# A change to a kernel

A Trainium2 kernel in Tile. Each change is traced through the code before it is run; then its result is given, and at the end why.

## The inputs

From the reference program:

~~~python
D_MODEL = 1024
BATCH = 1
SEQ = 1024
DEPTH = 1
MIX_WIDTH = D_MODEL
DIFF_WIDTH = MIX_WIDTH // 2
RET_WIDTH = MIX_WIDTH - DIFF_WIDTH
N_DIFF_HEADS = 4
DIFF_V_DIM = DIFF_WIDTH // N_DIFF_HEADS
DIFF_QK_DIM = DIFF_V_DIM // 2
N_RET_HEADS = 4
RET_V_DIM = RET_WIDTH // N_RET_HEADS
RET_QK_DIM = RET_V_DIM // 2
DIFF_QK_COLS = N_DIFF_HEADS * 2 * DIFF_QK_DIM
RET_QK_COLS = N_RET_HEADS * RET_QK_DIM
SPLIT_SIZES = (DIFF_QK_COLS, DIFF_QK_COLS, DIFF_WIDTH, RET_QK_COLS, RET_QK_COLS, RET_WIDTH, RET_WIDTH)
SPLIT_POINTS = (512, 1024, 1536, 1792, 2048, 2560)
IN_COLS = 3072
ROPE_THETA = 500000.0
ROPE_FRACTION = 4
RET_THETA = 10000.0
Q_BLOCK = 128
RET_CHUNK = 128
N_KEYS = 128
N_EXPERTS = N_KEYS * N_KEYS
PEER_HEADS = 8
PEER_TOPK = 16
PEER_KEY_DIM = 256
PEER_TOKEN_BLOCK = 128
EPS = 1e-6
kernel_name = 'hybrid_diffattn_retnet_peer_encoder'
_drawn_inputs = setup_inputs
def setup_inputs(seed: int = 0) -> dict:
    key = jax.random.key(seed)
    ks = jax.random.split(key, 16)
    f32 = jnp.float32
    nrm = jax.random.normal
    x = nrm(ks[0], (BATCH, SEQ, D_MODEL), f32)
    attn_norm_g = 1.0 + 0.02 * nrm(ks[1], (DEPTH, D_MODEL), f32)
    w_in = nrm(ks[2], (DEPTH, D_MODEL, IN_COLS), f32) * D_MODEL ** -0.5
    diff_lambda = 0.1 * nrm(ks[3], (DEPTH, 4, DIFF_QK_DIM), f32)
    diff_norm_g = 1.0 + 0.02 * nrm(ks[4], (DEPTH, DIFF_V_DIM), f32)
    gammas = 1.0 - jnp.exp2(-5.0 - jnp.arange(N_RET_HEADS, dtype=f32))
    base = jnp.log(-jnp.log(gammas))
    ret_log_decay = base[None, None, :] + 0.05 * nrm(ks[5], (DEPTH, 2, N_RET_HEADS), f32)
    ret_norm_g = 1.0 + 0.02 * nrm(ks[6], (DEPTH, N_RET_HEADS, RET_V_DIM), f32)
    w_out = nrm(ks[7], (DEPTH, MIX_WIDTH, D_MODEL), f32) * MIX_WIDTH ** -0.5
    ffn_norm_g = 1.0 + 0.02 * nrm(ks[8], (DEPTH, D_MODEL), f32)
    peer_w_query = nrm(ks[9], (DEPTH, D_MODEL, PEER_HEADS * PEER_KEY_DIM), f32) * D_MODEL ** -0.5
    peer_sub_keys = nrm(ks[10], (DEPTH, PEER_HEADS, 2, N_KEYS, PEER_KEY_DIM // 2), f32) * (PEER_KEY_DIM // 2) ** -0.5
    peer_u = nrm(ks[11], (DEPTH, N_EXPERTS, D_MODEL), f32) * D_MODEL ** -0.5
    peer_v = nrm(ks[12], (DEPTH, N_EXPERTS, D_MODEL), f32) * PEER_HEADS ** -0.5
    final_norm_g = 1.0 + 0.02 * nrm(ks[13], (D_MODEL,), f32)
    return {'x': x, 'attn_norm_g': attn_norm_g, 'w_in': w_in, 'diff_lambda': diff_lambda,
            'diff_norm_g': diff_norm_g, 'ret_log_decay': ret_log_decay, 'ret_norm_g': ret_norm_g,
            'w_out': w_out, 'ffn_norm_g': ffn_norm_g, 'peer_w_query': peer_w_query,
            'peer_sub_keys': peer_sub_keys, 'peer_u': peer_u, 'peer_v': peer_v,
            'final_norm_g': final_norm_g}
def setup_inputs(seed=0):
    import zlib
    import numpy as np
    out = dict(_drawn_inputs(seed))
    spreads = {}
    factors = {'diff_lambda': 5.582,
     'diff_norm_g': 10.19,
     'ret_norm_g': 11.058,
     'ffn_norm_g': 7.558,
     'final_norm_g': 20.765}
    for name, (base, spread) in spreads.items():
        noise = np.random.default_rng([zlib.crc32(name.encode()), seed]).standard_normal(out[name].shape)
        drawn = base * np.exp(spread * noise) if base else spread * noise
        out[name] = __import__('jax').numpy.asarray(drawn.astype(out[name].dtype))
    for name, factor in factors.items():
        out[name] = (out[name] * factor).astype(out[name].dtype)
    return out
~~~

## The kernel

This version passes the check below. Parts that the changes do not touch are left out, as marked.

~~~python
import math
from contextlib import ExitStack
import numpy as np
import concourse.bass as bass
import concourse.tile as tile
from concourse import mybir
from concourse.masks import make_identity
F32 = mybir.dt.float32
F32R = mybir.dt.float32r
I32 = mybir.dt.int32
BF16 = mybir.dt.bfloat16
U32 = mybir.dt.uint32
# ... lines 13 to 15 left out
PSUM = bass.MemoryType.PSUM
DRAM = bass.MemoryType.DRAM
P = 128
D = 1024
T = 1024
NT = T // P
DC = D // P
EPS = 1e-6
LAMBDA_INIT = 0.8 - 0.6 * math.exp(-0.3 * 0)
HP = 16
# ... lines 26 to 32 stand in the diff
EARLY = 1.0
# ... lines 34 to 40 stand in the diff
    nc = tc.nc
    V, S, G, PE = nc.vector, nc.scalar, nc.gpsimd, nc.tensor
    dbg = dbg or {}
    def bc(a, shape):
        return a.to_broadcast(shape)
    def split(hi, lo, src, scale=None):
        if scale is None:
            S.activation(hi, src, AF.Copy)
            V.tensor_tensor(lo, src, hi.bitcast(F32), op=ALU.subtract)
        else:
            S.activation(hi, src, AF.Copy, scale=scale)
            V.scalar_tensor_tensor(lo, src, scale, hi.bitcast(F32), op0=ALU.mult, op1=ALU.subtract)
    def mm3(out, ah, al, bh, bl, first, last):
        PE.matmul(out, ah, bh, start=first, stop=False)
        PE.matmul(out, ah, bl, start=False, stop=False)
        PE.matmul(out, al, bh, start=False, stop=last)
    with ExitStack() as top:
        const = top.enter_context(tc.tile_pool(name="const", bufs=1))
        dram = top.enter_context(tc.tile_pool(name="dram", bufs=1, space=DRAM))
        ident = const.tile([P, P], F32, name="ident")
# ... lines 61 to 67 left out
        v_dr = dram.tile([T, 2, 512], F32, name="v_dr")
        x1_dr = [dram.tile([P, D], F32, name=f"x1_dr{t}") for t in range(NT)]
        xn_dr = [dram.tile([P, D], F32, name=f"xn_dr{t}") for t in range(NT)]
        mixp = ExitStack()
        mx = mixp.enter_context(tc.tile_pool(name="mx", bufs=1))
        mixr = mx.tile([P, NT, 512], F32, name="mixr")
        kq = {}
        def load_k(h):
            kt = pk.tile([P, 2, 2, T], F32R, name="kt")
            qt = [pk.tile([P, 2, 512], F32R, name=f"qt{g}") for g in range(2)]
            k_dr = qk_dr["dk"][h].rearrange("s (m d) t -> d m s t", m=2)
            for u in range(2):
                s = slice(64 * u, 64 * u + 64)
                for m in range(2):
                    G.dma_start(kt[s, m], k_dr[:, m])
            kq[h] = kt, qt
        def load_q(h, g):
            q_dr = qk_dr["dq"][h].rearrange("s (m d) t -> s d m t", m=2)
            for u in range(2):
                s = slice(64 * u, 64 * u + 64)
                G.dma_start(kq[h][1][g][s], q_dr[u][:, :, g * 512:g * 512 + 512])
        with ExitStack() as es:
            rps = ExitStack()
            rp = rps.enter_context(tc.tile_pool(name="rp", bufs=1, side="right"))
            pa = es.enter_context(tc.tile_pool(name="pa", bufs=1))
            pw = es.enter_context(tc.tile_pool(name="pw", bufs=2))
            ps = es.enter_context(tc.tile_pool(name="pm", bufs=1, space=PSUM))
# ... lines 95 to 102 left out
            def consts():
                for n_, w in (("cos_r", 64), ("sin_r", 64), ("cos_d", 16), ("sin_d", 16)):
                    tabs[n_] = pa.tile([P, NT, w], F32, name=n_)
# ... lines 106 to 130 left out
            ones = pa.tile([P, 1], F32, name="ones")
# ... lines 132 to 137 left out
            def rope(t, x, n, half, nm):
# ... lines 139 to 141 left out
                t1 = pw.tile([P, n, w], F32, name="t1" + nm)
                t2 = pw.tile([P, n, w], F32, name="t2" + nm)
# ... lines 144 to 146 left out
                G.tensor_tensor(t2[:, :, half:w], g[:, :, 0:half],
                                bc(sin[:, t, None, half:w], [P, n, half]), op=ALU.mult)
                V.tensor_tensor(g[:, :, 0:w], t1, t2, op=ALU.add)
            def evac(nm, t, o):
                r = rsx[:, t:t + 1]
                if nm == "rqk":
                    S.activation(rqk[t][:, 0:256], o[:, 0:256], AF.Copy, scale=r)
                    S.activation(rqk[t][:, 256:512], o[:, 256:512], AF.Copy, scale=rsx8[:, t:t + 1])
                    rope(t, rqk[t], 8, 32, "r")
                elif nm == "rv":
                    S.activation(rv[t], o, AF.Copy, scale=r)
                elif nm == "rg":
                    S.activation(mixr[:, t], o, AF.Silu, scale=r)
                elif nm == "dv":
                    vs = pw.tile([P, 2, 512], F32R, name="vs")
                    split(vs[:, 0], vs[:, 1], o, r)
                    nc.sync.dma_start(v_dr[t * P:(t + 1) * P], vs.bitcast(F32))
                else:
                    qn = pw.tile([P, 512], F32, name="qn")
                    S.activation(qn, o, AF.Copy, scale=rsx8[:, t:t + 1] if nm == "dq" else r)
                    rope(t, qn, 8, 8, "d")
                    return qn
                return None
            def heads(nm, t, qn):
                p = ps.tile([P, 4, P], F32, name="tp")
                for h in range(4):
                    PE.transpose(p[:, h, :], qn[:, h * P:(h + 1) * P], ident)
                qs = pw.tile([P, 4, 2, P], F32R, name="qs")
                split(qs[:, :, 0], qs[:, :, 1], p)
                nc.sync.dma_start(qk_dr[nm].rearrange("h s p t -> p (h s) t")[:, :, t * P:(t + 1) * P],
                                  qs.rearrange("p h s t -> p (h s) t").bitcast(F32))
            st = [rp.tile([P, 4, P], F32, name=f"st{c}") for c in range(NT)]
            def retention():
# ... lines 180 to 182 left out
                for c in range(NT):
                    kd = pw.tile([P, 4, 2, 64], F32, name="kd")
# ... lines 185 to 204 left out
                for c in range(NT):
# ... lines 206 to 229 left out
                    po = ps.tile([P, 4, P], F32, name="ro")
# ... lines 231 to 236 left out
                    ce = pw.tile([P, 4, P], F32, name="ce")
                    V.tensor_tensor(ce, po, bc(mu[:, :, None], [P, 4, P]), op=ALU.subtract)
                    sq = pw.tile([P, 4, P], F32, name="sq", bufs=1)
                    S.activation(sq, ce, AF.Square)
                    sv = pw.tile([P, 4], F32, name="sv")
                    V.reduce_sum(sv, sq, axis=AX.X)
                    rs = pw.tile([P, 4], F32, name="rs")
                    tm = pw.tile([P, 4], F32, name="tm")
                    rsqrt(rs, sv, P, tm)
                    yield
                    sg = mixr[:, c]
                    V.tensor_tensor(ce, ce, bc(rs[:, :, None], [P, 4, P]), op=ALU.mult)
                    G.tensor_tensor(sg, sg, ret_g, op=ALU.mult)
                    G.tensor_tensor(sg, sg, ce.rearrange("p h d -> p (h d)"), op=ALU.mult)
            xs = {}
            def load_x(half, squares):
                xs["h"], xs["l"] = [], []
                for c in range(DC):
                    xr = pw.tile([P, 512], F32, name="xr")
                    nc.sync.dma_start(xr, ap["xT"][c * P:(c + 1) * P, half * 512:half * 512 + 512])
                    xh = pa.tile([P, 512], F32R, name=f"xh{c}", tag=f"xh{c}")
# ... lines 258 to 273 stand in the diff
            for gi, (half, nm) in enumerate(order):
                squares = ps.tile([P, 4, P], F32, name="ro") if gi in (0, 3) else None
                xg = iter(()) if half == at_half else load_x(half, squares)
                at_half = half
                os = [ps.tile([P, 512], F32, name="om", bufs=4) for _ in range(4)]
                for c2 in range(DC // 2):
                    for _ in range(2):
                        next(xg, None)
                    wr = pw.tile([P, 2, 512], F32, name="wr")
                    nc.sync.dma_start(wr, ap["w_in"][gidx[nm], c2])
                    wh = pw.tile([P, 2, 512], F32R, name="wh", bufs=4)
                    wl = pw.tile([P, 2, 512], F32R, name="wl", bufs=4)
                    split(wh, wl, wr)
                    ks = [(k, tt) for k in range(2) for tt in range(4)]
                    if c2 == DC // 2 - 1:
                        ks = [(k, tt) for tt in range(4) for k in range(2)]
# ... lines 290 to 304 left out
                if gi == 10:
                    for _ in ret:
                        pass
                    rps.close()
                    kqs = ExitStack()
                    pk = kqs.enter_context(tc.tile_pool(name="kq", bufs=2, side="right"))
                    load_k(0)
                    load_q(0, 0)
                for tt in range(4):
                    t = 4 * half + tt
                    qn = evac(nm, t, os[tt])
                    if qn is not None:
                        late.append((nm, t, qn))
# ... lines 318 to 337 stand in the diff
            l4 = lamt.rearrange("p (a b) d -> p a b d", b=2)
            V.tensor_tensor(lpr, l4[:, :, 0, :], l4[:, :, 1, :], op=ALU.mult)
            le = pc.tile([P, 2], F32, name="le")
            V.reduce_sum(le, lpr, axis=AX.X)
            S.activation(le, le, AF.Exp)
            nlam = pc.tile([P, 1], F32, name="nlam")
            V.tensor_tensor(nlam, le[:, 1:2], le[:, 0:1], op=ALU.subtract)
            V.tensor_scalar_add(nlam, nlam, -LAMBDA_INIT)
            dg = pc.tile([P, P], F32, name="dg")
            S.dma_start(dg, bc(ap["diff_g"], [P, P]))
            V.tensor_scalar_mul(dg, dg, 1.0 - LAMBDA_INIT)
            ah = [pc.tile([P, 4, 512], F32R, name=f"ah{k}", tag=f"ah{k}") for k in range(2)]
            al = [pc.tile([P, 4, 512], F32R, name=f"al{k}", tag=f"al{k}") for k in range(2)]
            vts, rc = {}, {}
            def load_v(h):
                vts[h] = pw.tile([P, 2, NT, P], F32R, name="vt")
                for u in range(2):
                    G.dma_start(vts[h][:, u],
                                      v_dr.rearrange("(t p) s c -> p s t c", p=P)[:, u, :, h * P:(h + 1) * P])
            def scores(h, g, t, between=None):
                kt, qt = kq[h][0], kq[h][1][g]
                tk = slice(t * P, t * P + P)
                if t == 0:
# ... lines 361 to 367 stand in the diff
                            PE.matmul(pq[:, ks], qt[:, m, tk], kt[:, m, r, ks], start=r == 0, stop=r == 1)
                    mxv = pw.tile([P, 1], F32, name="mxv", bufs=6)
                    V.tensor_reduce(mxv, pq, AX.X, ALU.max, negate=True)
                    em = pe.tile([P, T], F32, name="em")
                    se = pw.tile([P, 1], F32, name="se", bufs=6)
                    S.activation(em, pq, AF.Exp, bias=mxv, accum_out=se)
                    e.append(em)
                    sm.append(se)
                    if between is not None:
                        next(between, None)
                return e, sm
            def combine(h, g, t, e, sm):
                cf = pw.tile([P, 1], F32, name="cf", bufs=4)
                V.reciprocal(rc[h, g][:, t:t + 1], sm[0])
                V.reciprocal(cf, sm[1])
                V.scalar_tensor_tensor(cf, cf, sm[0], nlam, op0=ALU.mult, op1=ALU.mult)
                if t % 2:
                    V.scalar_tensor_tensor(e[0], e[1], cf, e[0], op0=ALU.mult, op1=ALU.add)
                else:
                    S.activation(e[1], e[1], AF.Copy, scale=cf)
                    G.tensor_tensor(e[0], e[0], e[1], op=ALU.add)
                return e[0]
# ... lines 390 to 396 stand in the diff
            def values(h, out):
                vt = vts[h]
                po = ps.tile([P, 512], F32, name="avp", bufs=1)
                for j in range(NT):
                    mm3(po, vt[:, 0, j], vt[:, 1, j], ah[j // 4][:, j % 4], al[j // 4][:, j % 4],
                        j == 0, j == NT - 1)
                    if j == 3:
                        yield
                oT = pw.tile([P, 512], F32, name="oT", bufs=1)
                S.activation(oT, po, AF.Copy)
                out.append(oT)
            def norm(h, g, oT):
                p = ps.tile([P, 4, P], F32, name="avp", bufs=1)
                for t in range(4):
                    PE.transpose(p[:, t, :], oT[:, t * P:t * P + P], ident)
                at = pw.tile([P, 4, P], F32, name="at", bufs=1)
                V.tensor_tensor(at, p, bc(rc[h, g][:, :, None], [P, 4, P]), op=ALU.mult)
                sq = pw.tile([P, 4, P], F32, name="asq", bufs=1)
                S.activation(sq, at, AF.Square)
                sv = pw.tile([P, 4], F32, name="asv")
                V.reduce_sum(sv, sq, axis=AX.X)
                rs = pw.tile([P, 4], F32, name="ars")
                tm = pw.tile([P, 4], F32, name="atm")
                rsqrt(rs, sv, P, tm)
# ... lines 421 to 434 stand in the diff
                    vg = values(done[0], oT)
                if u + 2 < len(units):
                    sc[u + 2] = scores(*units[u + 2], vg)
                if vg is not None:
                    for _ in vg:
                        pass
                if 0 <= u < len(units):
                    h, g, t = units[u]
                    if g == 0 and t == 1 and h < 3:
                        load_k(h + 1)
# ... lines 445 to 456 stand in the diff
                nc.sync.dma_start(dbg["mix"][t * P:(t + 1) * P, 0:512], mixa[:, t])
                nc.sync.dma_start(dbg["mix"][t * P:(t + 1) * P, 512:1024], mixr[:, t])
        nB = len(SETS["B"])
        wB = nB * P
        px = top.enter_context(tc.tile_pool(name="px", bufs=1, side="right"))
# ... lines 462 to 467 stand in the diff
        def turned(ps, nm, i, xn, tag):
            hs = slice(i * P, i * P + P)
            for k in range(2):
                p = ps.tile([P, 4, P], F32, name=tag)
                for j in range(4):
                    PE.transpose(p[:, j, :], xn[:, (4 * k + j) * P:(4 * k + j + 1) * P], ident)
                split(nT[nm][0][:, 4 * k:4 * k + 4, hs], nT[nm][1][:, 4 * k:4 * k + 4, hs], p)
        w = (nB + 1) // 2 * P
        SEGS = [[("B", 0, w)], [("B", w, wB), ("A0", 0, P)]]
        def query(pool, ps, segs, wh, wl, tag, aside):
            n = sum(e - b for seg in segs for _, b, e in seg)
# ... lines 479 to 481 left out
            for seg in segs:
                w = sum(e - b for _, b, e in seg)
                pq = ps.tile([P, w], F32, name=tag[0], bufs=tag[1])
                o = 0
                for nm, b, e in seg:
                    for c in range(DC):
                        mm3(pq[:, o:o + e - b], wh[:, c], wl[:, c], nT[nm][0][:, c, b:e], nT[nm][1][:, c, b:e],
                            c == 0, c == DC - 1)
                    o += e - b
                if aside:
                    q = pool.tile([P, w], F32, name="pqr")
                    S.activation(q, pq, AF.Copy)
                    S.activation(qh[:, at:at + w], pq, AF.Copy)
                    G.tensor_tensor(ql[:, at:at + w], q, qh[:, at:at + w].bitcast(F32), op=ALU.subtract)
                else:
# ... lines 497 to 551 stand in the diff
                    nc.sync.dma_start(xn_dr[t], xn)
                if "x1" in dbg:
# ... lines 554 to 584 stand in the diff
            return pool.tile([P, n, 8, TOPK], F32, name=f"sel{k}")
        def chosen(sel, i, j):
            ei, ej = [o[:, i].rearrange("p h k -> p (h k)") for o in sel[:2]]
            V.scalar_tensor_tensor(idx[:, j], ei, float(P), ej, op0=ALU.mult, op1=ALU.add)
        def experts(sel, n, segs, pq_, pw, ps, wb, tags, bufs, first=None):
            iot = pw.tile([P, TOPK, TOPK], BF16, name="iot", bufs=1)
            G.iota(iot, pattern=[[1, TOPK], [0, TOPK]], base=0, channel_multiplier=0,
                   allow_small_or_imprecise_dtypes=True)
            def top16(vals, idxs, s, n, nm):
                V.max(vals[:, 0:8], s)
                V.max_index(idxs[:, 0:8], vals[:, 0:8], s)
# ... lines 596 to 606 stand in the diff
                return cs
            def choose(h, cs, ti):
                tif = pw.tile([P, n, 2, TOPK], BF16, name="tif")
                V.tensor_copy(tif.rearrange("p n a k -> p (n a k)"), ti.rearrange("p n a k -> p (n a k)"))
                bv = pw.tile([P, n, TOPK], F32, name="bv")
# ... lines 612 to 617 stand in the diff
                ex = pw.tile([P, n, TOPK], F32, name="ex")
                V.tensor_scalar(f(ex), f(bp), 72.0, 0.0, op0=ALU.subtract, op1=ALU.max)
                tw = pw.tile([P, n, TOPK], F32, name="tw")
                V.tensor_scalar(f(tw), f(r8), 1.0, 0.0, op0=ALU.subtract, op1=ALU.max)
                row = pw.tile([P, n, TOPK], BF16, name="row")
                V.tensor_tensor(f(row), f(tw), f(ex), op=ALU.add)
                tc_ = pw.tile([P, n, TOPK], F32, name="tc_")
                V.scalar_tensor_tensor(f(tc_), f(r8), 2.0, f(r8), op0=ALU.is_ge, op1=ALU.mult)
                V.scalar_tensor_tensor(f(tc_), f(tc_), -8.0, f(bp), op0=ALU.mult, op1=ALU.add)
# ... lines 627 to 685 stand in the diff
        def halves(pool, a, bufs=2, tag="ur", queue=None):
            uh = pool.tile([P, DC, P], F32R, name="uh")
            ul = pool.tile([P, DC, P], F32R, name="ul")
            if tag == "ur":
                rooms = [(0, DC, pool.tile([P, DC, P], F32, name="ur", bufs=bufs))]
            else:
                rooms = [(b, b + 4, pool.tile([P, 512], F32, name=tag).rearrange("p (c e) -> p c e", e=P)) for b in (0, 4)]
            for b, e, ur in rooms:
                (queue or nc.sync).dma_start(ur, ap["ut"][a][:, b:e])
                S.activation(uh[:, b:e], ur, AF.Copy)
                G.tensor_tensor(ul[:, b:e], ur, uh[:, b:e].bitcast(F32), op=ALU.subtract)
            return uh, ul
        def products(ps, hf, bufs, uh, ul):
            w = wB // parts
            for r in range(parts):
                cs = slice(r * w, r * w + w)
                pa = ps.tile([P, w], F32, name="pa", bufs=bufs)
                for c in range(DC):
                    mm3(pa, uh[:, c], ul[:, c], nh[:, c, cs], nl[:, c, cs], c == 0, c == DC - 1)
                S.activation(hf[:, cs], pa, AF.Gelu)
# ... lines 706 to 712 stand in the diff
                            ("pq", "psc"), (3, 2), first)
            todo = list(BEFORE)
            def ahead():
                if todo:
                    a = todo.pop(0)
                    hf = pw.tile([P, wB], F32, name="hf")
                    products(ps, hf, 1, *halves(pw, a))
                    nc.sync.dma_start(hf_dr[BEFORE.index(a)], hf)
            for n, _ in enumerate(steps):
# ... lines 722 to 729 left out
        with ExitStack() as es:
            pc = es.enter_context(tc.tile_pool(name="gc", bufs=1))
            pw = es.enter_context(tc.tile_pool(name="gw", bufs=4))
            pg_ = es.enter_context(tc.tile_pool(name="gs", bufs=2))
            ps = es.enter_context(tc.tile_pool(name="gps", bufs=2, space=PSUM))
# ... lines 735 to 769 left out
        gp = top.enter_context(tc.tile_pool(name="gp", bufs=1, side="right"))
        late = {}
        def tail(t, o):
            pt, fin_g = late["pt"], late["fin_g"]
            sq = pt.tile([P, D], F32, name="rows2", bufs=ROWS2)
            sv = pt.tile([P, 1], F32, name="fsv", bufs=3)
            S.activation(sq, o, AF.Square, accum_out=sv)
            rs = pt.tile([P, 1], F32, name="frs", bufs=3)
            tm = pt.tile([P, 1], F32, name="ftm", bufs=3)
# ... lines 779 to 781 left out
        def later(ps):
            rest = SETS["A"][1:]
            with tc.tile_pool(name="se", bufs=1, side="right") as pe:
                n = len(rest)
                if n:
                    nT["A"] = [pe.tile([P, DC, n * P], F32R, name=n_) for n_ in ("nThA", "nTlA")]
                    for i, t in enumerate(rest):
                        xn = gp.tile([P, D], F32, name="rows", bufs=ROWS)
                        nc.sync.dma_start(xn, xn_dr[t])
                        turned(ps, "A", i, xn, "e2")
# ... lines 792 to 798 stand in the diff
            late["fin_g"] = late["pt"].tile([P, D], F32, name="fin_g")
            S.dma_start(late["fin_g"], bc(ap["fin_g"], [P, D]))
        def gather_tiles(other):
            count = [0]
            def rows(table, idx):
                count[0] += 1
                if late and count[0] % 2:
                    u = late["pt"].tile([P, D], F32, name="rows2", bufs=ROWS2)
                else:
                    u = gp.tile([P, D], F32, name="rows", bufs=ROWS)
# ... lines 809 to 811 left out
            for i, t in enumerate(SETS["A"]):
                xn = gp.tile([P, D], F32, name="xng")
# ... lines 814 to 832 left out
        with ExitStack() as es:
            pu = es.enter_context(tc.tile_pool(name="du", bufs=2))
            pc = es.enter_context(tc.tile_pool(name="dc", bufs=1))
            pd = es.enter_context(tc.tile_pool(name="dw", bufs=2))
            ps = es.enter_context(tc.tile_pool(name="dps", bufs=1, space=PSUM))
# ... lines 838 to 881 left out
            def up(g, k, hs):
                ks = slice(512 * k, 512 * k + 512)
# ... lines 884 to 898 left out
            for a in range(P):
                cur = nxt
# ... lines 901 to 960 left out
~~~

## The check

Each version is built for the chip and then run in the instruction-level simulator with its race detector on. The run must end, and the outputs must be finite and agree with the reference within bounds. A version can fail by a data race, a semaphore race, a deadlock, NaN or inf, wrong values, a read of memory that it has not written, or a refusal by the build. The simulator fills memory that was never written with NaN and refuses most reads of bytes that still belong to an earlier tile. Tile gives a tile its slot at its first write; tiles of one tag take their slots in the order in which the code first writes them, while other ready work may be reordered; a deadlock over slots is found when the kernel is built.

## Change 1, to the kernel above

~~~diff
--- before.py
+++ after.py
@@ -26,7 +26,13 @@
 TOPK = 16
 NCAND = 80
 NG = 3
-SETS = {"A": list(range(NG)), "B": list(range(NG, NT))}
+SQ = 4
+PV = 1
+MV = 0
+LATE = 1
+LT = 0
+AE = 5
+SETS = {"A": list(range(NT - NG, NT)), "B": list(range(NT - NG))}
 GB = 4
 RATE = 6.0
 EVERY = 6
@@ -34,7 +40,12 @@
 ROWS = 5
 BEFORE = (15, 40, 65, 90, 115)
 AT = (8, 15)
-ROWS_OUT = (4, 5, 6, 7, 0, 1, 2, 3)
+WO_R = (-2, -1, 0, 1)
+WO_A = (27, 28, 29, 30)
+RET0 = 2
+RET2 = ()
+RX = 2
+RV = ()
 ROWS2 = 6
 GROUPS = (("rqk", 1536), ("rv", 2048), ("rg", 2560), ("dq", 0), ("dk", 512), ("dv", 1024))
 def peer_layer(tc, ap, dbg=None):
@@ -258,16 +269,22 @@
                     xl = pa.tile([P, 512], F32R, name=f"xl{c}", tag=f"xl{c}")
                     split(xh, xl, xr, attn_g[:, c:c + 1])
                     if squares is not None:
-                        sq = pw.tile([P, 512], F32, name="xsq")
-                        G.tensor_tensor(sq, xr, xr, op=ALU.mult)
-                        for t in range(4):
-                            PE.matmul(squares[:, 0, t:t + 1], sq[:, t * P:t * P + P], ones,
-                                      start=c == 0 and t == 0, stop=c == DC - 1 and t == 3)
+                        sq = pw.tile([P, 512], F32, name="xsq", bufs=3)
+                        if c % SQ:
+                            S.activation(sq, xr, AF.Square)
+                        else:
+                            G.tensor_tensor(sq, xr, xr, op=ALU.mult)
+                        if c:
+                            G.tensor_tensor(sq, sq, total, op=ALU.add)
+                        total = sq
+                        if c == DC - 1:
+                            for t in range(4):
+                                PE.matmul(squares[:, 0, t:t + 1], sq[:, t * P:t * P + P], ones, start=t == 0, stop=t == 3)
                     xs["h"].append(xh)
                     xs["l"].append(xl)
                     yield
             order = [(1, "rqk"), (1, "rv"), (1, "rg"), (0, "rqk"), (0, "rv"), (0, "rg"), (0, "dq"), (0, "dk"), (0, "dv"),
-                     (1, "dk"), (1, "dq"), (1, "dv")]
+                     (1, "dv"), (1, "dk"), (1, "dq")]
             gidx = {n_: i for i, (n_, _) in enumerate(GROUPS)}
             ret = retention()
             credit, at_half, late = 0.0, None, []
@@ -318,20 +335,22 @@
         mixa = mixp.enter_context(tc.tile_pool(name="mxa", bufs=1)).tile([P, NT, 512], F32, name="mixa")
         wop = ExitStack()
         wo0 = wop.enter_context(tc.tile_pool(name="wo0", bufs=1))
-        wo1 = wop.enter_context(tc.tile_pool(name="wo1", bufs=1))
+        pm = wop.enter_context(tc.tile_pool(name="om", bufs=2))
         woh, wol = {}, {}
-        def load_wo(pool, c, lo):
+        def load_wo(c):
             wr = wo0.tile([P, D], F32, name="wor")
             nc.sync.dma_start(wr, ap["w_out"][c * P:(c + 1) * P, :])
-            woh[c] = pool.tile([P, D], F32R, name=f"woh{c}")
-            wol[c] = pool.tile([P, D], F32R, name=f"wol{c}")
+            woh[c] = wo0.tile([P, D], F32R, name=f"woh{c % 4}")
+            wol[c] = wo0.tile([P, D], F32R, name=f"wol{c % 4}")
             S.activation(woh[c], wr, AF.Copy)
-            lo.tensor_tensor(wol[c], wr, woh[c].bitcast(F32), op=ALU.subtract)
+            G.tensor_tensor(wol[c], wr, woh[c].bitcast(F32), op=ALU.subtract)
         with ExitStack() as es:
-            pe = es.enter_context(tc.tile_pool(name="ae", bufs=6))
+            pe = es.enter_context(tc.tile_pool(name="ae", bufs=AE))
             pw = es.enter_context(tc.tile_pool(name="aw", bufs=2))
             pc = es.enter_context(tc.tile_pool(name="ac", bufs=1))
             ps = es.enter_context(tc.tile_pool(name="aps", bufs=2, space=PSUM))
+            scps = ExitStack()
+            psc = scps.enter_context(tc.tile_pool(name="scps", bufs=2, space=PSUM, side="right"))
             lamt = pc.tile([P, 4, 64], F32, name="lamt")
             S.dma_start(lamt, bc(ap["diff_lambda"], [P, 256]).rearrange("p (a d) -> p a d", d=64))
             lpr = pc.tile([P, 2, 64], F32, name="lpr")
@@ -361,7 +380,7 @@
                     rc[h, g] = pw.tile([P, 4], F32, name="rcs", bufs=3)
                 e, sm = [], []
                 for m in range(2):
-                    pq = ps.tile([P, T], F32, name="scp")
+                    pq = psc.tile([P, T], F32, name="scp")
                     for k in range(2):
                         ks = slice(512 * k, 512 * k + 512)
                         for r in range(2):
@@ -390,7 +409,7 @@
             def turn(t, aa):
                 tk = slice(t * P, t * P + P)
                 for k in range(2):
-                    p = ps.tile([P, 4, P], F32, name="trp", bufs=3)
+                    p = ps.tile([P, 4, P], F32, name="trp", bufs=2)
                     for j in range(4):
                         PE.transpose(p[:, j, :], aa[:, (4 * k + j) * P:(4 * k + j + 1) * P], ident)
                     split(ah[k][:, :, tk], al[k][:, :, tk], p)
@@ -421,14 +440,49 @@
                 G.tensor_tensor(at, at, bc(rs[:, :, None], [P, 4, P]), op=ALU.mult)
                 G.tensor_tensor(mixa[:, 4 * g:4 * g + 4, h * P:(h + 1) * P], at,
                                 bc(dg[:, None, :], [P, 4, P]), op=ALU.mult)
+            def turn_mix(mix, t, p):
+                mh = pm.tile([P, 4, P], F32R, name="mh")
+                ml = pm.tile([P, 4, P], F32R, name="ml")
+                for j in range(4):
+                    PE.transpose(p[:, j, :], mix[:, t, j * P:(j + 1) * P], ident)
+                split(mh, ml, p)
+                return mh, ml
+            def add(o, t, r):
+                mh, ml = turned_mix[t]
+                ks = slice(512 * r, 512 * r + 512)
+                for c in range(4):
+                    mm3(o, mh[:, c], ml[:, c], woh[c][:, ks], wol[c][:, ks], c == 0, c == 3)
+                return o
+            def retained():
+                for t in range(NT):
+                    mh, ml = turn_mix(mixr, t, ps.tile([P, 4, P], F32, name="rpp", bufs=1))
+                    yield
+                    for r in range(2):
+                        ks = slice(512 * r, 512 * r + 512)
+                        xt = pw.tile([P, 512], F32, name="rxt", bufs=RX)
+                        nc.sync.dma_start(xt, ap["x"][t * P:(t + 1) * P, ks])
+                        po = ps.tile([P, 512], F32, name="rpp", bufs=1)
+                        for j in range(4):
+                            mm3(po, mh[:, j], ml[:, j], woh[4 + j][:, ks], wol[4 + j][:, ks], j == 0, j == 3)
+                        if r in RV:
+                            V.tensor_tensor(xt, po, xt, op=ALU.add)
+                        else:
+                            xp = pw.tile([P, 512], F32, name="rxp", bufs=1)
+                            S.activation(xp, po, AF.Copy)
+                            G.tensor_tensor(xt, xp, xt, op=ALU.add)
+                        nc.sync.dma_start(x1_dr[t][:, ks], xt)
+                        yield
             units = [(h, g, t) for h in range(4) for g in range(2) for t in range(4)]
             load_q(0, 1)
             load_v(0)
             sc, aas = {}, {}
+            rpart = retained()
             done, oT = None, []
             for u in range(-2, len(units) + 1):
                 if oT:
                     norm(*done, oT.pop())
+                if u in WO_R:
+                    load_wo(4 + WO_R.index(u))
                 vg = None
                 if u > 0 and u % 4 == 0:
                     done = units[u - 1][:2]
@@ -445,12 +499,25 @@
                         load_q(h + 1, 0)
                         load_q(h + 1, 1)
                         load_v(h + 1)
-                    if u >= 12 and u % 4 == 0:
-                        load_wo(wo0 if u < 28 else wo1, ROWS_OUT[(u - 12) // 4], G)
+                    if u >= RET0:
+                        next(rpart, None)
+                        if u in RET2:
+                            next(rpart, None)
+                    if u in WO_A:
+                        load_wo(WO_A.index(u))
                     turn(t, aas.pop(u))
                 if u + 2 < len(units):
                     aas[u + 2] = combine(*units[u + 2], *sc.pop(u + 2))
+            scps.close()
+            oops = ExitStack()
+            poo = oops.enter_context(tc.tile_pool(name="oops", bufs=4, space=PSUM, side="right"))
+            todo = [(nm, i, t) for nm in ("B", "A") for i, t in enumerate(SETS[nm])]
+            turned_mix, ahead = {}, {}
+            for _, _, t in todo[:2]:
+                turned_mix[t] = turn_mix(mixa, t, ps.tile([P, 4, P], F32, name="trp", bufs=2))
             norm(3, 1, oT.pop())
+            for _, _, t in todo[:2]:
+                ahead[t] = [add(poo.tile([P, 512], F32, name="oop"), t, r) for r in range(2)]
         kqs.close()
         if "mix" in dbg:
             for t in range(NT):
@@ -462,6 +529,9 @@
         nT = {"B": [px.tile([P, DC, wB], F32R, name=n_) for n_ in ("nThB", "nTlB")]}
         idx = px.tile([P, NG, P], I32, name="idx")
         gate = px.tile([P, NG, P], F32, name="gate")
+        oes = ExitStack()
+        pow_ = oes.enter_context(tc.tile_pool(name="ow", bufs=2))
+        pc = oes.enter_context(tc.tile_pool(name="oc", bufs=1))
         p0 = ExitStack()
         pn = p0.enter_context(tc.tile_pool(name="pn", bufs=1, side="right"))
         nT["A0"] = [pn.tile([P, DC, P], F32R, name=n_) for n_ in ("nTh0", "nTl0")]
@@ -497,55 +567,32 @@
                     split(qh[:, at:at + w], ql[:, at:at + w], pq)
                 at += w
             return qh, ql
-        def weights(pool, hp, wb):
-            wr = pool.tile([P, 9, P], F32, name="wqr", bufs=wb)
+        def weights(pool, hp):
+            wr = pool.tile([P, 9, P], F32, name="wqr")
             nc.sync.dma_start(wr, ap["wq"][hp])
-            wh = pool.tile([P, 9, P], F32R, name="wqh", bufs=wb)
-            wl = pool.tile([P, 9, P], F32R, name="wql", bufs=wb)
+            wh = pool.tile([P, 9, P], F32R, name="wqh")
+            wl = pool.tile([P, 9, P], F32R, name="wql")
             S.activation(wh, wr, AF.Copy)
             G.tensor_tensor(wl, wr, wh.bitcast(F32), op=ALU.subtract)
             return wh, wl
         pw0 = p0.enter_context(tc.tile_pool(name="wq0", bufs=1, side="right"))
         with ExitStack() as es:
-            pm = es.enter_context(tc.tile_pool(name="om", bufs=2))
-            pm1 = es.enter_context(tc.tile_pool(name="om1", bufs=1))
-            pw = es.enter_context(tc.tile_pool(name="ow", bufs=2, side="right"))
-            pc = es.enter_context(tc.tile_pool(name="oc", bufs=1))
             ps = es.enter_context(tc.tile_pool(name="ops", bufs=2, space=PSUM))
             ffn_g = pc.tile([P, D], F32, name="ffn_g")
-            S.dma_start(ffn_g, bc(ap["ffn_g"], [P, D]))
-            todo = [(nm, i, t) for nm in ("B", "A") for i, t in enumerate(SETS[nm])]
-            open_, turned_mix = {}, {}
-            def turn_mix(t, k):
-                mh = pm.tile([P, 4, P], F32R, name=f"mh{k}")
-                ml = pm.tile([P, 4, P], F32R, name=f"ml{k}")
-                p = ps.tile([P, 4, P], F32, name="otp")
-                for j in range(4):
-                    PE.transpose(p[:, j, :], (mixa, mixr)[k][:, t, j * P:(j + 1) * P], ident)
-                split(mh, ml, p)
-                turned_mix[t, k] = mh, ml
-            def add(t, k):
-                mh, ml = turned_mix.pop((t, k))
-                if k:
-                    open_[t] = [ps.tile([P, 512], F32, name="oop", bufs=5) for _ in range(2)]
-                for j in range(4):
-                    c = 4 * k + j
-                    for r in range(2):
-                        ks = slice(512 * r, 512 * r + 512)
-                        mm3(open_[t][r], mh[:, j], ml[:, j], woh[c][:, ks], wol[c][:, ks], c == 4, c == 3)
+            nc.sync.dma_start(ffn_g, bc(ap["ffn_g"], [P, D]))
             def project(nm, t):
-                xt = pw.tile([P, D], F32, name="xres")
-                S.dma_start(xt, ap["x"][t * P:(t + 1) * P, :])
-                add(t, 0)
-                for r, o in enumerate(open_.pop(t)):
+                xt = pow_.tile([P, D], F32, name="xres")
+                nc.sync.dma_start(xt, x1_dr[t])
+                for r in range(2):
                     ks = slice(512 * r, 512 * r + 512)
+                    o = ahead[t][r] if t in ahead else add(poo.tile([P, 512], F32, name="oop"), t, r)
                     V.tensor_tensor(xt[:, ks], o, xt[:, ks], op=ALU.add)
                 nc.sync.dma_start(x1_dr[t], xt)
-                sv = pw.tile([P, 1], F32, name="osv")
-                xn = pw.tile([P, D], F32, name="xn")
+                sv = pow_.tile([P, 1], F32, name="osv")
+                xn = pow_.tile([P, D], F32, name="xn")
                 S.activation(xn, xt, AF.Square, accum_out=sv)
-                rs = pw.tile([P, 1], F32, name="ors")
-                tm = pw.tile([P, 1], F32, name="otm")
+                rs = pow_.tile([P, 1], F32, name="ors")
+                tm = pow_.tile([P, 1], F32, name="otm")
                 rsqrt(rs, sv, D, tm)
                 V.scalar_tensor_tensor(xn, xt, rs, ffn_g, op0=ALU.mult, op1=ALU.mult)
                 if nm == "A":
@@ -554,31 +601,21 @@
                     nc.sync.dma_start(dbg["x1"][t * P:(t + 1) * P, :], xt)
                     nc.sync.dma_start(dbg["xn"][t * P:(t + 1) * P, :], xn)
                 return xn
-            t0, t1 = todo[0][2], todo[1][2]
-            turn_mix(t0, 1)
-            turn_mix(t1, 1)
-            add(t0, 1)
-            load_wo(pm1, 1, V)
-            turn_mix(t0, 0)
-            for c in (2, 3):
-                load_wo(pc, c, V)
-            add(t1, 1)
             last = None
             for u, (nm, i, t) in enumerate(todo):
                 if u + 2 < len(todo):
-                    turn_mix(todo[u + 2][2], 1)
+                    t2 = todo[u + 2][2]
+                    turned_mix[t2] = turn_mix(mixa, t2, ps.tile([P, 4, P], F32, name="otp"))
                 xn = project(nm, t)
                 if u == 1:
-                    first = weights(pw0, 0, 1)
-                if u + 1 < len(todo):
-                    turn_mix(todo[u + 1][2], 0)
-                if u + 2 < len(todo):
-                    add(todo[u + 2][2], 1)
+                    first = weights(pw0, 0)
                 if last is not None:
                     turned(ps, *last, "otp")
                     if last[0] == "A0":
                         first = first, query(pn, ps, SEGS, *first, ("pq", 1), False)
                 last = (nm, i, xn) if nm == "B" else ("A0", 0, xn) if i == 0 else None
+        oes.close()
+        oops.close()
         wop.close()
         mixp.close()
         def slots(pool, n, k):
@@ -596,11 +633,11 @@
                 s2 = pw.tile([P, n], F32, name="s2" + nm)
                 V.match_replace(s2, vals[:, 0:8], s, -3.4e38)
                 V.max(vals[:, 8:16], s2)
-                V.max_index(idxs[:, 8:16], vals[:, 8:16], s2)
+                return V.max_index(idxs[:, 8:16], vals[:, 8:16], s2).ins
             def pairs(tv):
                 cs = pw.tile([P, n, NCAND], F32, name="cs")
                 V.tensor_tensor(cs[:, :, 0:16], bc(tv[:, :, 0, 0:1], [P, n, 16]), tv[:, :, 1, :], op=ALU.add)
-                G.tensor_tensor(cs[:, :, 16:72].rearrange("p n (r w) -> p n r w", w=8),
+                (V if PV else G).tensor_tensor(cs[:, :, 16:72].rearrange("p n (r w) -> p n r w", w=8),
                                 bc(tv[:, :, 0, 1:8, None], [P, n, 7, 8]),
                                 bc(tv[:, :, 1, None, 0:8], [P, n, 7, 8]), op=ALU.add)
                 V.tensor_tensor(cs[:, :, 72:80], tv[:, :, 0, 8:16], bc(tv[:, :, 1, 0:1], [P, n, 8]), op=ALU.add)
@@ -612,6 +649,9 @@
                 bp = pw.tile([P, n, TOPK], U32, name="bp")
                 for t in range(n):
                     top16(bv[:, t], bp[:, t], cs[:, t], NCAND, "c")
+                be = pw.tile([P, n, TOPK], F32, name="be")
+                V.tensor_tensor(be, bv, bc(bv[:, :, 0:1], [P, n, TOPK]), op=ALU.subtract)
+                S.activation(be, be, AF.Exp)
                 f = lambda a: a.rearrange("p n k -> p (n k)")
                 r8 = pw.tile([P, n, TOPK], U32, name="r8")
                 V.tensor_scalar(f(r8), f(bp), 3, None, op0=ALU.logical_shift_right)
@@ -627,59 +667,79 @@
                 col = pw.tile([P, n, TOPK], BF16, name="col")
                 V.tensor_tensor(f(col), f(tc_), f(ex), op=ALU.subtract)
                 sh = [P, n, TOPK, TOPK]
+                last = h == 7
+                def summed(a, eq):
+                    en = G if a and not last else V
+                    for m in (8, 4, 2):
+                        en.tensor_tensor(eq[:, :, 0:m], eq[:, :, 0:m], eq[:, :, m:2 * m], op=ALU.add)
+                    en.tensor_tensor(sel[a][:, :, h], eq[:, :, 0], eq[:, :, 1], op=ALU.add)
+                eqs = []
                 for a, pl in ((0, row), (1, col)):
                     eq = pw.tile(sh, BF16, name="eq")
                     V.tensor_tensor(eq, bc(pl[:, :, None, :], sh), bc(iot[:, None, :, :], sh), op=ALU.is_equal)
-                    last = h == 7
-                    (V if last and not a else G).tensor_tensor(eq, eq, bc(tif[:, :, a, :, None], sh), op=ALU.mult)
-                    for m in (8, 4, 2):
-                        (G if a and not last else V).tensor_tensor(eq[:, :, 0:m], eq[:, :, 0:m], eq[:, :, m:2 * m], op=ALU.add)
-                    (G if a and not last else V).tensor_tensor(sel[a][:, :, h], eq[:, :, 0], eq[:, :, 1], op=ALU.add)
+                    (V if not a and (last or MV) else G).tensor_tensor(eq, eq, bc(tif[:, :, a, :, None], sh), op=ALU.mult)
+                    if wb > 1 and LATE:
+                        eqs.append((a, eq))
+                    else:
+                        summed(a, eq)
                 g3 = sel[2][:, :, h]
-                be = pw.tile([P, n, TOPK], F32, name="be")
-                V.tensor_tensor(be, bv, bc(bv[:, :, 0:1], [P, n, TOPK]), op=ALU.subtract)
-                S.activation(be, be, AF.Exp)
                 sm = pw.tile([P, n], F32, name="gsm")
                 V.reduce_sum(sm, be, axis=AX.X)
                 V.reciprocal(sm, sm)
                 V.tensor_tensor(g3, be, bc(sm[:, :, None], [P, n, TOPK]), op=ALU.mult)
+                yield
+                for p in eqs:
+                    summed(*p)
             def q_of(w):
                 return query(pw, ps, segs, *w, (tags[0], bufs[0]), wb > 1)
-            ws = {hp: weights(pq_, hp, wb) for hp in range(first is not None, wb)}
+            ws = {hp: weights(pq_[hp % wb], hp) for hp in range(first is not None, wb)}
             if first is not None:
                 ws[0], cur = first
             else:
                 cur = q_of(ws[0])
-            waiting = None
+            waiting, summing = None, iter(())
             for hp in range(HP):
                 if hp % 2 == 0:
                     tv = pw.tile([P, n, 2, TOPK], F32, name="tv")
                     ti = pw.tile([P, n, 2, TOPK], U32, name="ti")
                 (qh, ql), (wh, wl) = cur, ws[hp]
                 more = hp + 1 < HP
-                if wb > 1 and more and hp:
+                if wb > 1 and more and hp > 1:
                     cur = q_of(ws[hp + 1])
                 yield
                 sc = ps.tile([P, n, P], F32, name=tags[1], bufs=bufs[1])
                 for t in range(n):
                     s = slice(t * P, t * P + P)
                     mm3(sc[:, t], qh[:, s], ql[:, s], wh[:, 8], wl[:, 8], True, True)
-                if wb > 1 and more and not hp:
-                    cur = q_of(ws[1])
+                if wb > 1 and more and hp < 2:
+                    cur = q_of(ws[hp + 1])
                 if hp + wb < HP:
-                    ws[hp + wb] = weights(pq_, hp + wb, wb)
+                    ws[hp + wb] = weights(pq_[hp % wb], hp + wb)
                 for t in range(n):
-                    top16(tv[:, t, hp % 2], ti[:, t, hp % 2], sc[:, t], P, "s")
+                    top = top16(tv[:, t, hp % 2], ti[:, t, hp % 2], sc[:, t], P, "s")
+                    if t == LT or not t:
+                        ltop = top
                 if hp % 2:
+                    if wb > 1:
+                        with tc.issue_after(ltop):
+                            for _ in summing:
+                                pass
+                    else:
+                        for _ in summing:
+                            pass
                     waiting = hp // 2, pairs(tv), ti
                 elif waiting:
-                    choose(*waiting)
+                    summing = choose(*waiting)
+                    next(summing)
+                    if not LATE:
+                        next(summing, None)
                     waiting = None
                 if wb == 1 and more:
                     yield
                     cur = q_of(ws[hp + 1])
             yield
-            choose(*waiting)
+            for _ in choose(*waiting):
+                pass
         nh, nl = nT["B"]
         parts = 1 if nB <= 4 else 2
         hf_dr = dram.tile([max(1, len(BEFORE)), P, wB], F32, name="hf_dr")
@@ -706,7 +766,7 @@
         early = ExitStack()
         selE = [slots(early.enter_context(tc.tile_pool(name=f"sel{k}", bufs=1)), nB + 1, k) for k in range(3)]
         with ExitStack() as es:
-            pq_ = es.enter_context(tc.tile_pool(name="swq", bufs=3))
+            pq_ = {k: es.enter_context(tc.tile_pool(name=f"swq{k}", bufs=1)) for k in (1, 2, 0)}
             pw = es.enter_context(tc.tile_pool(name="sw", bufs=2))
             ps = es.enter_context(tc.tile_pool(name="sps", bufs=2, space=PSUM))
             steps = experts(selE, nB + 1, SEGS, pq_, pw, ps, 3,
@@ -792,7 +852,7 @@
                         yield
                     sel = [slots(pe, n, k) for k in range(2)]
                     sel.append(gate[:, 1:].rearrange("p n (h k) -> p n h k", k=TOPK))
-                    yield from experts(sel, n, [[("A", 0, n * P)]], pe, pe, ps, 1, ("e2", "e2"), (1, 1))
+                    yield from experts(sel, n, [[("A", 0, n * P)]], [pe], pe, ps, 1, ("e2", "e2"), (1, 1))
                     for i in range(n):
                         chosen(sel, i, i + 1)
             late["pt"] = top.enter_context(tc.tile_pool(name="pt", bufs=1, side="right"))
~~~

### Trace

1. The diff in order.
 - Constants: SETS becomes A=[5,6,7], B=[0..4]; ROWS_OUT goes; new knobs.
 - `load_x`: squares are summed in SBUF (`xsq`, bufs=3), then four matmuls into `squares`.
 - `order`: positions 9, 10, 11 become dv, dk, dq; before they were dk, dq, dv.
 - `load_wo`: one pool `wo0`, tags `woh{c % 4}`, `wol{c % 4}`; `pm` moves forward.
 - Attention pools: `ae` 6 to 5, `scp` into `scps`, `trp` 3 to 2, new `rpp`, `rxt`, `rxp`.
 - `turn_mix`, `add`, `retained`; loads at `WO_R`, `WO_A`; `oops` with 4 banks.
 - `project`: reads `x1_dr` instead of x; `oes` pools.
 - `weights` without `wb`; pools `swq{k}`; `choose` becomes a generator; `issue_after`.

2. Squares. At c=0 `S.activation` is skipped since `c % SQ` is 0, so G squares. At c=1 ACT squares and G adds `total`, the tile of c=0. At c=7, `sq` holds the sum of eight; four matmuls of `ones` write columns 0 to 3, with start only at t=0. The bits of columns 1 to 3 are then clear and they overwrite. Live tiles are two, with three slots. The values match the earlier per-chunk accumulation.

3. `order`. Which later lines count on positions? `if gi == 10:` stands at line 305, unchanged, and holds `load_k(0)` and `load_q(0, 0)`. Numbering the new list: 0 to 2 half 1 rqk, rv, rg; 3 to 5 half 0 rqk, rv, rg; 6 (0,dq); 7 (0,dk); 8 (0,dv); 9 (1,dv); 10 (1,dk); 11 (1,dq).
 The body of iteration 10 runs the matmuls, then the block at line 305, then `for tt in range(4)` with `qn = evac(nm, t, os[tt])` and `late.append((nm, t, qn))`. For dk, `evac` returns `qn` and writes no DRAM. Only `heads` writes `qk_dr[nm]`, at columns `t * P:(t + 1) * P`. For dk and t=4..7, `qn` does not exist until after `load_k(0)` has been written in program order.
 `load_k` does `G.dma_start(kt[s, m], k_dr[:, m])`, where `k_dr` spans all T=1024 tokens. Columns 512 to 1023 of `qk_dr["dk"][0]` therefore have no earlier writer. In the old order (1,dk) was iteration 9, so its entries could be drained during iteration 10, in lines 290 to 304, before line 305.

4. Could the left-out lines 290 to 304 supply those writes? They lie before line 305 inside the iteration, while the dk results for half 1 come from `evac` after it. At iteration 10 `late` can contain at most earlier groups' entries; (1,dv) at iteration 9 adds none, because `evac` returns None for dv. No content of those lines can turn a `qn` not yet evacuated. Could Tile reorder the load behind the later write? Its dependencies follow program order: a read followed by a write is an ordering of the write after the read. So the load goes first on every schedule.

5. The last group has the same question. (1,dq) is iteration 11; its `evac` appends four entries for t=4..7 after the last pass through lines 290 to 304. Line 317 is the append, and line 318 is `mixa = ...`. The diff prints 318 to 337 in full and holds no call of `heads`. So columns 512 to 1023 of `qk_dr["dq"]` are never written for any head. `load_q(0, 1)` reads `g * 512:g * 512 + 512` with g=1, which is exactly those columns. In the old order dv came last and appended nothing, so no drain was owed at the end.

6. `load_q(0, 0)` reads dq columns 0 to 511, group 6; those entries could be drained during iterations 7 to 9. This one closes.

7. Output weights. `load_wo(4..7)` runs at u=-2..1; `retained` makes 24 yields. Its calls start at u=2, so call 24, which writes the last r of t=7, falls at u=25, and u=26 exhausts it. `load_wo(0)` comes at u=27, taking `woh0` after the last reader of `woh[4]` in the code. No stale read follows.

8. PSUM during attention: `scp` 2 tiles of 4 KiB = 4 banks, `trp` 2, `avp` 1, `rpp` 1, total 8. After `scps.close()`, `oop` takes 4. Later `otp` 2 and `pq` 1 (384 columns) make 7 with `oop`. Both fit the eight banks that the Trainium skill's PSUM page gives.

9. SBUF in attention, bytes: `mixr` and `mixa` 32768; `wo0` 36864; `om` 8192; `ae` 20480; `aw` about 29472; `ac` about 34880; `kq` 49152. The sum is 211808 against the SBUF page's approximately 208 KiB, 212992. About 1184 bytes remain; `ident` takes 512, and the other `const` tiles are in lines left out. The total cannot be completed; no refusal follows from the printed lines.

10. Slots. `em` with 5: unit u+2's tiles may wait for `turn(u)`, written later, but `turn(u)` needs only `aas[u]` and `trp`, neither from scores of u+2. `mh` with 2: at u=2 of the output loop `turn_mix` of t=4 precedes `add` of t=2, yet that add needs only earlier splits and `oop` slots freed by `project` of t=0. Neither is a cycle.

11. `retained` reads `mixr` after iteration 10 exhausted `ret`; each half row of `x1_dr` is written by it before `project` reads it. `turn_mix(mixa, 0)` and `(mixa, 1)` follow `norm(3,0)` at u=29. `choose`: `summing` is exhausted at the next odd hp, before `waiting` is set again, and the last call is looped to its end. These close.

12. Weighing. The reads in steps 3 and 5 are certain on every schedule. `load_k(0)` is the first met: it takes bytes of `qk_dr["dk"]` that nothing has written, which the simulator holds as NaN. The SBUF margin is only possible. The forecast is a failure by a read of never-written DRAM, with NaN as the alternative label.

Verdict before the run: it reads memory that it has not written, or goes out of bounds (chance of passing: 4 in 100).

### Result

The version produced NaN or inf.

~~~text
NonfiniteError: dk_dr_68 has 65536 nan elements, 50%
~~~

## Trying a fix

Step 3 found it: `load_k(0)` reads `dk_dr_68` before (1, dk) is evacuated; 65536 is half of one 64 by 2 by 1024 read. Step 5 is the same slip for dq. Both halves must be written before their loads, so the two positions of dv must be restored.

~~~diff
--- before.py
+++ after.py
@@ -285,5 +285,5 @@
                     yield
             order = [(1, "rqk"), (1, "rv"), (1, "rg"), (0, "rqk"), (0, "rv"), (0, "rg"), (0, "dq"), (0, "dk"), (0, "dv"),
-                     (1, "dv"), (1, "dk"), (1, "dq")]
+                     (1, "dk"), (1, "dq"), (1, "dv")]
             gidx = {n_: i for i, (n_, _) in enumerate(GROUPS)}
             ret = retention()
~~~

With dk in iteration 9, its entries can drain in iteration 10 before `load_k(0)`; dq drains in iteration 11, and dv owes none. This is the order of the passing kernel, and lines 290 to 304 likely serve it unchanged. No tile is added. The failing version was built, so space and slots held. A fault in `retained`, `project` or `choose` could still have been hidden by the early stop, but none shows in the printed lines. Chance of passing: 84 in 100.

The patched version passed the check.

The passing run confirms the restored order on the simulator; the patched version was not run on a chip. The patch cures the fault and gives up only the change's earlier place for dv. "must be restored" is too strong: the load block could follow the loop, after a last drain of `late` through `heads`, at the price of starting the loads later. The forecast's drain in iterations 10 and 11 is a guess at left-out lines 290 to 304.

## Why change 1 failed

The bytes of a DRAM tile that a load takes have to be written, in program order, before that load; for a load that comes first, Tile orders only the later write behind it. The NaN fill comes from the check. Before the change, dk at position 9 and dq at position 10 protected the loads, with dv, which adds nothing to `late`, last; the drain itself is in lines left out. A chip would be harmed: no store precedes the load, so half of head 0's keys, and by step 5 half of every head's queries, would be whatever DRAM held.

The trace in hindsight. Step 3 decided the case, by numbering the groups against `gi == 10`, and step 4 closed the escape through the left-out lines. The run was reported as NaN in the dk tensor, which is step 12's alternative label rather than its first one. Step 6 leans on left-out lines for when entries drain; the clean half supports the drain of first-half dk only. Step 5's second fault, in dq, never showed in a run of its own; the patched version lacks it, since dv is last again. Step 10 says that `turn(u)` needs only `aas[u]` and `trp`; it also overwrites `ah` and `al`, so it waits for the matmuls of `values` that read them. Those do not wait for the `em` tiles of unit u+2, so the step's conclusion stands. Step 9's total was left open by the printed lines; the build accepted the failing version, since the run reached the simulator, so its pools fitted.

To carry over. When a change reorders a list whose loop triggers work at a fixed index and defers stores by an iteration, renumber the list and check that every deferred store is issued at all, in the loop or in a drain after it, and before the first load of its bytes.
